# A change to a kernel

A Trainium2 kernel in Tile. Each change is traced through the code before it is run; then its result is given, and at the end why.

## The inputs

From the reference program:

~~~python
D_MODEL = 1024
BATCH = 1
SEQ = 2048
DEPTH = 1
CTX_LEN = 256
GRID_W = 64
EPS = 1e-6
NEG_INF = -1e30
GDN_HEADS = 4
GDN_DK = 128
GDN_DV = 128
GDN_QKV = GDN_HEADS * (2 * GDN_DK + GDN_DV)
GDN_WIDTH = GDN_HEADS * GDN_DV
SHORT_CONV = 5
CHUNK = 64
ATT_HEADS = 8
ATT_KV_HEADS = 2
ATT_GROUP = ATT_HEADS // ATT_KV_HEADS
ATT_HD = 64
ATT_WIDTH = ATT_HEADS * ATT_HD
ATT_KV_WIDTH = ATT_KV_HEADS * ATT_HD
WINDOW = 128
ATT_BLOCK = 128
ROPE_BASE = 10000.0
AXIS_DIM = ATT_HD // 2
STATE_SIZES = (GDN_QKV, 2 * GDN_HEADS, 2 * GDN_HEADS, ATT_KV_WIDTH, ATT_KV_WIDTH)
REST_SIZES = (GDN_WIDTH, ATT_WIDTH, ATT_WIDTH, D_MODEL, D_MODEL)
N_STATE = GDN_QKV + 4 * GDN_HEADS + 2 * ATT_KV_WIDTH
N_IN = N_STATE + GDN_WIDTH + 2 * ATT_WIDTH + 2 * D_MODEL
kernel_name = 'hybrid_gdn_swa_prefix_dit'
_drawn_inputs = setup_inputs
def setup_inputs(seed: int = 0) -> dict:
    key = jax.random.key(seed)
    ks = jax.random.split(key, 18)
    f32 = jnp.float32
    def nrm(k, shape, s):
        return jax.random.normal(k, shape, f32) * s
    x = nrm(ks[0], (BATCH, SEQ, D_MODEL), 1.0)
    c = nrm(ks[1], (BATCH, D_MODEL), 1.0)
    ctx = nrm(ks[2], (BATCH, CTX_LEN, D_MODEL), 1.0)
    c_ctx = nrm(ks[3], (D_MODEL,), 1.0)
    norm_w = 1.0 + nrm(ks[4], (DEPTH, D_MODEL), 0.02)
    w_mod = nrm(ks[5], (DEPTH, D_MODEL, 3 * D_MODEL), 0.5 * D_MODEL ** -0.5)
    b_mod = nrm(ks[6], (DEPTH, 3 * D_MODEL), 0.01)
    w_in = nrm(ks[7], (DEPTH, D_MODEL, N_IN), D_MODEL ** -0.5)
    conv_w = nrm(ks[8], (DEPTH, SHORT_CONV, GDN_QKV), SHORT_CONV ** -0.5)
    a_log = jnp.log(jax.random.uniform(ks[9], (DEPTH, 2, GDN_HEADS), f32, 1.0, 16.0))
    dt = jnp.exp(jax.random.uniform(ks[10], (DEPTH, 2, GDN_HEADS), f32, math.log(1e-3), math.log(1e-1)))
    dt_bias = dt + jnp.log(-jnp.expm1(-dt))
    gdn_norm_w = 1.0 + nrm(ks[11], (DEPTH, GDN_DV), 0.02)
    q_norm_w = 1.0 + nrm(ks[12], (DEPTH, ATT_HD), 0.02)
    k_norm_w = 1.0 + nrm(ks[13], (DEPTH, ATT_HD), 0.02)
    sink = nrm(ks[14], (DEPTH, ATT_HEADS), 0.5)
    w_proj_a = nrm(ks[15], (DEPTH, GDN_WIDTH, D_MODEL), GDN_WIDTH ** -0.5)
    w_proj_b = nrm(ks[16], (DEPTH, ATT_WIDTH, D_MODEL), ATT_WIDTH ** -0.5)
    w_out = nrm(ks[17], (DEPTH, D_MODEL, D_MODEL), D_MODEL ** -0.5)
    return {'x': x, 'c': c, 'ctx': ctx, 'c_ctx': c_ctx, 'norm_w': norm_w, 'w_mod': w_mod,
            'b_mod': b_mod, 'w_in': w_in, 'conv_w': conv_w, 'a_log': a_log, 'dt_bias': dt_bias,
            'gdn_norm_w': gdn_norm_w, 'q_norm_w': q_norm_w, 'k_norm_w': k_norm_w, 'sink': sink,
            'w_proj_a': w_proj_a, 'w_proj_b': w_proj_b, 'w_out': w_out}
def setup_inputs(seed=0):
    import zlib
    import numpy as np
    out = dict(_drawn_inputs(seed))
    spreads = {}
    factors = {'ctx': 7.737,
     'c_ctx': 3.769,
     'norm_w': 8.0,
     'b_mod': 8.0,
     'a_log': 3.843,
     'gdn_norm_w': 8.0,
     'q_norm_w': 8.0,
     'k_norm_w': 8.0,
     'sink': 8.0}
    for name, (base, spread) in spreads.items():
        noise = np.random.default_rng([zlib.crc32(name.encode()), seed]).standard_normal(out[name].shape)
        drawn = base * np.exp(spread * noise) if base else spread * noise
        out[name] = jnp.asarray(drawn.astype(out[name].dtype))
    for name, factor in factors.items():
        out[name] = (out[name] * factor).astype(out[name].dtype)
    return out
~~~

## The kernel

This version passes the check below. Parts that the changes do not touch are left out, as marked.

~~~python
from contextlib import ExitStack, nullcontext
import numpy as np
import concourse.bass as bass
import concourse.tile as tile
from concourse import mybir
F32 = mybir.dt.float32
F32R = mybir.dt.float32r
BF16 = mybir.dt.bfloat16
AF = mybir.ActivationFunctionType
ALU = mybir.AluOpType
AX = mybir.AxisListType
PSUM = bass.MemoryType.PSUM
DRAM = bass.MemoryType.DRAM
L, LC, D = 2048, 256, 1024
KT = D // 128
NB, NCB = L // 128, LC // 128
NC = NB + NCB
H = 4
EPS = 1e-6
C_ST, C_QB = 1536, 2320
C_ZA, C_ZB, C_GA, C_GB = 1808, 2832, 3344, 4368
NST = 272
VB, SB, KB = 1, 1, 1
def f32(ap):
    return ap.bitcast(F32)
def hybrid(tc, ins, out, dbg=None, upto=9):
    nc = tc.nc
    V, S, G, T = nc.vector, nc.scalar, nc.gpsimd, nc.tensor
    ctx = ExitStack()
    with ctx:
        _hybrid(ctx, tc, nc, V, S, G, T, ins, out, dbg, upto)
def _hybrid(ctx, tc, nc, V, S, G, T, ins, out, dbg, upto):
    dma = nc.sync.dma_start
    adma = nc.scalar.dma_start
    dram = ctx.enter_context(tc.tile_pool(name="dram", bufs=1, space=DRAM))
    cst = ctx.enter_context(tc.tile_pool(name="cst", bufs=1))
    pers = ctx.enter_context(tc.tile_pool(name="pers", bufs=1))
    def dscr(name, shape, dt=F32):
        return dram.tile(shape, dt, name=name)
    def mem(tag):
        if dbg is not None:
            print("MEM", tag, tile.free_sbuf_bytes_per_partition(tc))
    def dump(name, t):
        if dbg is not None and name in dbg:
            dma(dbg[name], t)
    ident = cst.tile([128, 128], F32, name="ident")
    dma(ident, ins["k_mats"][0])
    identr = cst.tile([128, 128], F32R, name="identr")
    V.tensor_copy(identr, ident)
    w_in = ins["w_in"][0]
    expo = cst.tile([128, 2], F32, name="expo")
    V.memset(expo[:, 0:1], -0.5)
    V.memset(expo[:, 1:2], 0.5)
    def rsq(o, x, j=0):
        G.tensor_tensor(o, x, expo[:, j:j + 1].to_broadcast(list(x.shape)), op=ALU.pow)
    modA = pers.tile([128, KT, 2], F32, name="modA")
    modB = pers.tile([128, KT, 2], F32, name="modB")
    silc = pers.tile([128, KT, 2], F32, name="silc")
    bg = pers.tile([128, NC, 16], F32, name="bg")
    al = pers.tile([128, 8], F32, name="al")
    dtb = pers.tile([128, 8], F32, name="dtb")
    rstd = pers.tile([128, NC], F32, name="rstd")
    beta = pers.tile([128, NC, 8], F32, name="beta")
    g = pers.tile([128, NC, 8], F32, name="g")
    ghi = pers.tile([128, NC, 8], F32R, name="ghi")
    glo = pers.tile([128, NC, 8], F32R, name="glo")
# ... lines 67 to 92 left out
    def hpool(name, groups):
        p = tc.tile_pool(name=name, bufs=1, side="right", reuse_waits="tile")
        hpools.append(p)
        p_ = p.__enter__()
        for gi in groups:
            n = LC if gi == 4 else 512
            hh[gi] = p_.tile([128, KT, n], F32R, name=f"hh{gi}", tag=f"hh{gi}")
            hl[gi] = p_.tile([128, KT, n], F32R, name=f"hl{gi}", tag=f"hl{gi}")
        return p_
# ... lines 102 to 105 left out
    def psum_phase(side, **banks):
        if pst[side]:
            pst[side][0].__exit__(None, None, None)
            pst[side] = None
        if banks:
            pst["n"] += 1
            pool = tc.tile_pool(name=f"ps{pst['n']}", bufs=1, space=PSUM, side=side, reuse_waits="tile")
            pst[side] = (pool, pool.__enter__(), banks)
            for tag, n in banks.items():
                pst[side][1].tile([128, 1024 if tag == "sc" else 512], F32, name=f"{tag}_", tag=tag, bufs=n)
    def psum(tag, shape, dt=F32, name=None):
        _, p, banks = pst["left" if tag in pst["left"][2] else "right"]
        return p.tile(shape, dt, name=name or tag, tag=tag, bufs=banks[tag])
    def acc(shape, dt=F32, name="acc"):
        return psum("acc", shape, dt, name)
    psum_phase("left", acc=3)
    psum_phase("right", hps=4, kt=1)
    def hsrc(c):
        if c < NCB:
            return hh[4][:, :, c * 128:c * 128 + 128], hl[4][:, :, c * 128:c * 128 + 128]
        b = c - NCB
        o = (b % 4) * 128
        return hh[b // 4][:, :, o:o + 128], hl[b // 4][:, :, o:o + 128]
    def scalars1():
# ... lines 130 to 133 left out
        V.tensor_scalar(beta, beta, 1.0, None, op0=ALU.add)
        V.reciprocal(beta, beta)
        buf = py.tile([128, 516], F32, name="spb", tag="y", bufs=4)
# ... lines 137 to 139 left out
        S.activation(e, e, AF.Exp, scale=-1.0)
        V.tensor_scalar(d, e, 2.0, None, op0=ALU.add)
        V.reciprocal(d, d)
        V.tensor_tensor(e, e, d, op=ALU.mult)
        V.tensor_tensor(d, e, e, op=ALU.mult)
        p = py.tile([128, 512], F32, name="spp", tag="cacc")[:, 0:144].rearrange("p (c n) -> p c n", n=8)
# ... lines 146 to 149 left out
        V.tensor_tensor(p, p, e, op=ALU.mult)
        V.tensor_scalar(xx, xx, 0.0, None, op0=ALU.max)
        V.scalar_tensor_tensor(p, p, 2.0, xx, op0=ALU.mult, op1=ALU.add)
        V.tensor_tensor(g, p, al.unsqueeze(1).to_broadcast(sh), op=ALU.mult)
        V.tensor_copy(ghi, g)
        V.tensor_tensor(glo, g, f32(ghi), op=ALU.subtract)
    def decays(pool, matr, c, le, ge):
        dps = psum("gps", [128, H, 128], name="dps")
        n = 0
        for d, m in ((0, le), (1, ge)):
            for gx in (ghi, glo):
                gm = (pool.tile([128, H, 128], F32R, name="gm", bufs=2) if n < 2 else pb.tile([128, H, 128], F32R, name="gm", tag="dtl", bufs=1) if n == 2 else pb.tile([128, H, 128], F32R, name="gm", tag="st"))
# ... lines 162 to 169 left out
        dt = pb.tile([128, H, 128], F32, name="dt", tag="o")
        S.activation(dt, dps, AF.Exp)
        adma(Dsp[c], dt)
    def mod_gate(pool, ones):
        for n in range(2):
            cs_ = slice(2 * D + n * 512, 2 * D + n * 512 + 512)
            gacc = pool.tile([128, 512], F32, name="gacc", bufs=1)
            for k in range(KT):
                wm = pool.tile([128, 512], F32, name="wmg", bufs=2)
# ... lines 179 to 186 left out
            grow = ev.tile([1, 512], F32, name="grow", tag="rt")
# ... lines 188 to 192 left out
    def weights(src, kt, by_act=False):
        wh = wq.tile([128, KT, 128], F32R, name="wh")
        wl = wq.tile([128, KT, 128], F32R, name="wl")
        for k in range(0, kt, 4):
            wr = wq.tile([128, 4, 128], F32, name="wr", bufs=2)
            dma(wr, src[k * 128:(k + 4) * 128].rearrange("(k p) c -> p k c", p=128))
            if by_act:
                S.copy(wh[:, k:k + 4], wr)
            else:
                G.tensor_scalar(wh[:, k:k + 4], wr, 1.0, 1.0, op0=ALU.mult, op1=ALU.mult)
            V.tensor_tensor(wl[:, k:k + 4], wr, f32(wh[:, k:k + 4]), op=ALU.subtract)
        return wh, wl
    ORDER = [8, 9, 10, 11, 4, 5, 6, 7]
    if True:
        px_ = tc.tile_pool(name="p0x", bufs=4, reuse_waits="tile")
        px = px_.__enter__()
        pm_ = tc.tile_pool(name="p0m", bufs=1, side="right", reuse_waits="tile")
        pm = pm_.__enter__()
        rows = pm.tile([40, 128], F32, name="rows")
# ... lines 212 to 216 left out
        craw = pm.tile([128, 40], F32, name="craw")
# ... lines 218 to 220 left out
        ct = pm.tile([128, KT, 2], F32, name="ct")
        S.activation(ct, cc_, AF.Tanh, scale=0.5)
        V.scalar_tensor_tensor(ct, ct, 1.0, cc_, op0=ALU.add, op1=ALU.mult)
        V.tensor_scalar(silc, ct, 0.5, None, op0=ALU.mult)
        sil4 = pm.tile([128, KT, 4], F32R, name="sil4")
        V.tensor_copy(sil4[:, :, 0:2], silc)
        V.tensor_tensor(sil4[:, :, 2:4], silc, f32(sil4[:, :, 0:2]), op=ALU.subtract)
        sel = pm.tile([4, 2], F32, name="sel")
        V.tensor_tensor(sel, ident[0:4, 0:2], ident[0:4, 2:4], op=ALU.add)
        def load_x(c):
            xt = px.tile([128, D], F32, name="xt")
            src = ins["ctx"][0, c * 128:(c + 1) * 128] if c < NCB else ins["x"][0, (c - NCB) * 128:(c - NCB + 1) * 128]
            dma(xt, src)
            return xt
        def norm_x(c, xt):
            ss = px.tile([128, 2], F32, name="ss")
            for j in range(2):
                junk = px.tile([128, 512], BF16, name="junk", bufs=1)
# ... lines 239 to 241 left out
                else:
                    junk2 = px.tile([128, 512], BF16, name="junk2", bufs=1)
# ... lines 244 to 250 left out
        modT = pm.tile([128, 16, 2], F32, name="modT")
        for j in range(2):
            mps = [psum("acc" if n == 0 else "hps", [4, 512], name=f"mps{n}") for n in range(2)]
            for k in range(KT):
                wm = pm.tile([128, D], F32, name="wm", bufs=7)
                wm_dma = dma(wm, ins["w_mod"][0, k * 128:(k + 1) * 128, j * D:j * D + D])
                wmh = pm.tile([128, D], F32R, name="wmh", bufs=2)
                wml = pm.tile([128, D], F32R, name="wml", bufs=2)
# ... lines 259 to 268 left out
            mrow = pm.tile([4, D], F32, name="mrow", tag="wm", bufs=7)
# ... lines 270 to 280 left out
        def make_h(xts, hi, lo, cc):
            n = len(xts) * 128
            for k in range(0, KT, 2):
                h32 = px.tile([128, 2, 256], F32, name="h32", bufs=2)
                for i in range(2):
                    ps = psum("hps", [128, 512])
                    for j, xt in enumerate(xts):
                        T.transpose(ps[:, j * 128:(j + 1) * 128], xt[:, (k + i) * 128:(k + i + 1) * 128], ident)
                    S.activation(h32[:, i, :n], ps[:, :n], AF.Identity, scale=modA[:, k + i, cc:cc + 1],
                                 bias=modB[:, k + i, cc:cc + 1])
                G.tensor_scalar(hi[:, k:k + 2], h32[:, :, :n], 1.0, 1.0, op0=ALU.mult, op1=ALU.mult)
                V.tensor_tensor(lo[:, k:k + 2], h32[:, :, :n], f32(hi[:, k:k + 2]), op=ALU.subtract)
# ... lines 293 to 295 left out
        pa_ = tc.tile_pool(name="p1a", bufs=2, side="right", reuse_waits="tile")
        pa = pa_.__enter__()
        pw_ = tc.tile_pool(name="p1w", bufs=1, side="right", reuse_waits="tile")
        pw = pw_.__enter__()
        make_h(pre, hh[4], hl[4], 1)
        def tm_weights(col, n):
            wh = pw.tile([128, KT, NST], F32R, name="wh", tag="wh")
            wl = pw.tile([128, KT, NST], F32R, name="wl", tag="wl")
            for k in range(KT):
                wr = pw.tile([128, NST], F32, name="wr", tag="wr", bufs=3)
                dma(wr[:, :n], w_in[k * 128:(k + 1) * 128, col:col + n])
                S.copy(wh[:, k, :n], wr[:, :n])
                V.tensor_tensor(wl[:, k, :n], wr[:, :n], f32(wh[:, k, :n]), op=ALU.subtract)
            return wh[:, :, :n], wl[:, :, :n]
        def tm_dense(c, wh, wl, n):
            ps = acc([128, 512], name="tmps")
            xh, xl = hsrc(c)
            for k in range(KT):
                T.matmul(ps[:, :n], lhsT=xh[:, k], rhs=wh[:, k], start=k == 0, stop=False)
                T.matmul(ps[:, :n], lhsT=xl[:, k], rhs=wh[:, k], start=False, stop=False)
                T.matmul(ps[:, :n], lhsT=xh[:, k], rhs=wl[:, k], start=False, stop=k == KT - 1)
            return ps[:, :n]
# ... lines 318 to 322 left out
        def norm_w(pool, nm):
            wn = pool.tile([128, 2, 64], F32, name="wn", bufs=1)
            with tc.issue_after(wm_dma.ins):
                dma(wn[:, 0], ins[nm].to_broadcast([128, 64]))
            x, y = (wn[:, j].rearrange("p (a h f) -> p a h f", a=2, h=2) for j in range(2))
            G.tensor_copy(y[:, :, 0], x[:, :, 1])
            G.tensor_copy(y[:, :, 1], x[:, :, 0])
            return wn
        wn = norm_w(pa, "k_norm_w")
        def qk_norm_rope(pool, bufs, ps, nh, c, wn):
            ps = ps.rearrange("p (h d) -> p h d", d=64)
            sq = pool.tile([128, 4, 64], F32, name="sq", tag="sq", bufs=bufs)
            S.activation(sq[:, :nh], ps, AF.Square)
            ss = pool.tile([128, 4], F32, name="ssn", bufs=bufs)
# ... lines 337 to 339 left out
            xn = pool.tile([128, 4, 64], F32, name="xn", bufs=bufs)[:, :nh]
# ... lines 341 to 345 left out
            cw = pool.tile([128, 2, 64], F32, name="cw", bufs=bufs)
# ... lines 347 to 349 left out
            t2 = pool.tile([128, 4, 64], F32, name="t2", tag="sq", bufs=bufs)[:, :nh]
# ... lines 351 to 358 left out
        def state_pair(c, pss):
            vst = pa.tile([128, 2, 2, 2, 64], F32R, name="vst", bufs=VB)
            sq = pa.tile([128, 4, 64], F32, name="sq", bufs=SB)
# ... lines 362 to 368 left out
            ss = pa.tile([128, 4], F32, name="ssn")
# ... lines 370 to 372 left out
            xn = pa.tile([128, 4, 64], F32, name="xn", bufs=SB)
# ... lines 374 to 379 left out
            else:
                cw = pa.tile([128, 2, 2, 64], F32, name="cw")
# ... lines 382 to 384 left out
                t2 = pa.tile([128, 4, 64], F32, name="t2", tag="sq", bufs=SB)
# ... lines 386 to 394 left out
            kh = pa.tile([128, 4, 2, 2, 64], F32R, name="kh", bufs=KB)
# ... lines 396 to 398 left out
            ks = pa.tile([128, 2, 2, 2, 128], F32, name="ks", bufs=KB)
# ... lines 400 to 407 left out
        def q_block(pool, c, hv, ps, wn):
            y = qk_norm_rope(pool, 2, ps, 4, c, wn)
            qh = pb.tile([128, 4, 2, 64], F32R, name="qh", tag="st")
            S.copy(qh[:, :, 0], y)
            V.tensor_tensor(qh[:, :, 1], y, f32(qh[:, :, 0]), op=ALU.subtract)
            kt = psum("zt", [128, 4, 128], F32R)
            for h in range(4):
                T.transpose(kt[:, h], qh[:, h].rearrange("p x d -> p (x d)"), identr)
            qs = pb.tile([128, 4, 128], F32, name="qs", tag="o")
            S.copy(qs, f32(kt))
            adma(Qsp[c - NCB, :, hv * 4:hv * 4 + 4], qs)
        mem("p1a")
        state_pair(0, [tm_dense(c, wh, wl, NST) for c in range(NCB)])
        for gi in range(8):
# ... lines 422 to 429 left out
            if gi == 7:
                px_.__exit__(None, None, None)
                wq_ = tc.tile_pool(name="wts", bufs=2, reuse_waits="tile")
# ... lines 433 to 439 left out
    pers2_ = tc.tile_pool(name="pers2", bufs=1)
    pers2 = pers2_.__enter__()
    mats = pers2.tile([128, 5, 128], F32, name="mats")
    dma(mats, ins["k_mats"][1:6].rearrange("m p c -> p m c"))
    le, ge, gt, lt, ones = (mats[:, j] for j in range(5))
    br = pers2.tile([128, NC, 8], F32, name="br")
    brs = pers2.tile([128, NC, 8], F32, name="brs")
    npre = pers2.tile([128, NC, 8], F32, name="npre")
    suf = pers2.tile([128, NC, 8], F32, name="suf")
    tot = pers2.tile([128, NC, 8], F32, name="tot")
    ssk = pers2.tile([128, NC, H], F32, name="ssk")
    rk2 = pers2.tile([128, NC, H], F32, name="rk2")
    rin = pers2.tile([128, NC, H], F32, name="rin")
    alpha = pers2.tile([128, NB, H], F32, name="alpha")
    cw = pers2.tile([128, 12, 5], F32, name="cw")
    def fm_dense(ps, w, xh, xl, kt=KT):
        wh, wl = w
        for k in range(kt):
            T.matmul(ps, lhsT=wh[:, k], rhs=xh[:, k], start=k == 0, stop=False)
            T.matmul(ps, lhsT=wh[:, k], rhs=xl[:, k], start=False, stop=False)
            T.matmul(ps, lhsT=wl[:, k], rhs=xh[:, k], start=False, stop=k == kt - 1)
    def scalars2(pool):
# ... lines 462 to 470 left out
        V.tensor_tensor(brs, br, suf, op=ALU.mult)
        for j in range(2):
            ps = psum("zt", [72, 128])
            T.transpose(ps, br[:, j * 9:j * 9 + 9].rearrange("p c d -> p (c d)"), ident)
            bt = pool.tile([72, 128], F32, name="bt", tag="st")
# ... lines 476 to 478 left out
    ev_ = tc.tile_pool(name="ev", bufs=2, reuse_waits="tile")
    ev = ev_.__enter__()
    py_ = tc.tile_pool(name="p1y", bufs=2, reuse_waits="tile")
    py = py_.__enter__()
    pb_ = tc.tile_pool(name="p1b", bufs=2, reuse_waits="tile")
# ... lines 484 to 487 left out
    def conv(y, m, n):
        a = py.tile([128, 512], F32, name="cacc")[:, :n]
        S.activation(a, y[:, 0:n], AF.Copy, scale=cw[:, m, 0:1])
        for t in range(1, 5):
            V.scalar_tensor_tensor(a, y[:, t:t + n], cw[:, m, t:t + 1], a, op0=ALU.mult, op1=ALU.add)
        S.activation(y[:, 0:n], a, AF.Tanh, scale=0.5)
        last_conv[0] = V.scalar_tensor_tensor(a, y[:, 0:n], 1.0, a, op0=ALU.add, op1=ALU.mult)
        return a
    def decay_of(h, c0, nn):
        dt = pb.tile([128, 4, 128], F32, name="dtl", bufs=1)[:, :nn]
        dma(dt, Dsp[c0:c0 + nn, :, h].rearrange("c p i -> p c i"))
        return dt
    def spill_blocks(d, t, c0, nn, h):
        for b in range(2):
            r = slice(b * 64, b * 64 + 64)
            dma(Nsp[d][c0:c0 + nn, h, b].rearrange("c r i -> r c i"), t[r, :, r])
        dma(offsp[d][c0:c0 + nn, :, h].rearrange("c r i -> r c i"), t[64:128, :, 0:64])
    def finish(m, z, c0, n):
# ... lines 506 to 510 left out
        if m < 4:
            dma(qTsp[h, :, b0 * 128:b0 * 128 + n], z)
            kT = pb.tile([128, 4, 128], F32, name="kTl", tag="st")
# ... lines 514 to 519 left out
        if m < 8:
            dt = decay_of(h, c0, nn)
            for j in range(nn):
                junk = pb.tile([128, 128], BF16, name="junk", bufs=1)
# ... lines 524 to 528 left out
            p = pb.tile([128, 4, 128], F32, name="p", tag="o")[:, :nn]
# ... lines 530 to 534 left out
        if m >= 4:
            st = pb.tile([128, 4, 128], F32, name="st")[:, :nn]
            S.copy(st, ps[:, :nn])
            spill((ksp if m < 8 else vsp)[c0:c0 + nn, :, h], st)
        if 4 <= m < 8:
# ... lines 540 to 542 left out
            pt = pb.tile([128, 4, 128], F32, name="pt", tag="o")[:, :nn]
            S.copy(pt, pps[:, :nn])
            spill_blocks(0, pt, c0, nn, h)
    def qkv(order, after, w=None, beside=()):
        w = w or weights(w_in[:, order[0] * 128:order[0] * 128 + 128], KT)
        beside = iter(beside)
        for mi, m in enumerate(order):
# ... lines 550 to 552 left out
            for si, (xh, xl, c0, n) in enumerate(segs):
                ps = acc([128, 512], name="lps")[:, :n]
                fm_dense(ps, w, xh, xl)
                y = py.tile([128, 516], F32, name="y", bufs=4)
# ... lines 557 to 589 left out
    dc_ = tc.tile_pool(name="decay", bufs=1, side="right", reuse_waits="tile")
    dc = dc_.__enter__()
    def all_decays():
        matr = ev.tile([128, 4, 128], F32R, name="matr", tag="rt")[:, 0:2]
        V.tensor_copy(matr, mats[:, 2:4])
        scalars1()
        for c in range(NC):
            decays(dc, matr, c, le, ge)
            yield
# ... lines 599 to 603 left out
    def q_pass(pool):
        wn = norm_w(pool, "q_norm_w")
        for hv in range(2):
            wh = pool.tile([128, KT, 256], F32R, name="qwh", bufs=1)
            wl = pool.tile([128, KT, 256], F32R, name="qwl", bufs=1)
            col = C_QB + hv * 256
            for k in range(0, KT, 2):
                wr = wq.tile([128, 2, 256], F32, name="wrq", tag="wr")
# ... lines 612 to 618 left out
    with tc.tile_pool(name="q_pass", bufs=2, side="right", reuse_waits="tile") as pq:
# ... lines 620 to 623 left out
    bs_ = tc.tile_pool(name="base", bufs=1, side="right", reuse_waits="tile")
    bs = bs_.__enter__()
    def runs(chunks):
        out = []
        for i, c in enumerate(chunks):
            if out and c == out[-1][1] + out[-1][2]:
                out[-1][2] += 1
            else:
                out.append([i, c, 1])
        return out
    def base(si, npool, pool, fr, bk):
        n = 8 * len(fr)
        h1 = max(32, n)
        N = npool.tile([128, 64, 64], F32, name="N")
        nb = npool.tile([128, 64], F32, name="nb")
# ... lines 639 to 653 left out
        A = N[0:h1 + n]
        for m in range(1, 63):
            tmp = pool.tile([128, 1376], F32, name="btmp")
# ... lines 657 to 673 left out
    def base4(fr, bk):
        N = bs2.tile([128, 64, 64], F32, name="N")
        nb = bs2.tile([128, 64], F32, name="nb")
        buf = bs2.tile([128, 1376], F32, name="btmp")
        X = buf[:, 0:1024].rearrange("p (r s) -> p r s", s=16)
# ... lines 679 to 699 left out
        for d, chunks in ((0, fr), (1, bk)):
            for ci, c in enumerate(chunks):
                for q in range(4):
                    p0 = q * 32 + d * 16 + ci * 8
                    dma(X4sp[d, ci, q], X[p0:p0 + 8])
    def rest(ev, m, by_act):
        col, dst, mm = ((C_ZA, zasp, m) if m < 4 else (C_ZB, zbsp, m - 4) if m < 8 else
                        (C_GA, gasp, m - 8) if m < 16 else (C_GB, gbsp, m - 16))
        w = weights(w_in[:, col + mm * 128:col + mm * 128 + 128], KT, by_act)
        return w, dst, mm
    def rest_run(ev, job, m, gi):
        w, dst, mm = job
        ps = acc([128, 512], name="rps")
        fm_dense(ps, w, hh[gi], hl[gi])
        t = ev.tile([128, 512], F32, name="rt", bufs=2)
        S.activation(t, ps, AF.Tanh, scale=0.5)
        if m < 8:
            V.scalar_tensor_tensor(t, t, 1.0, ps, op0=ALU.add, op1=ALU.mult)
        (dma if m < 8 else adma)(dst[gi][mm], t)
    BESIDE = 15
    PACE = -1
    NWO = 5
    LAT = lambda *cs: [NCB + c for c in cs]
# ... lines 723 to 725 left out
    psum_phase("right", mg0=1, mg1=1, og=1, gd0=1, gd1=1)
    def gates(ms, gis, beside=(), by_act=False):
        beside = iter(beside)
        job = rest(ev, ms[0], by_act)
        for i, m in enumerate(ms):
            for j, gi in enumerate(gis):
                rest_run(ev, job, m, gi)
                if j == 0:
                    nxt = rest(ev, ms[i + 1], by_act) if i + 1 < len(ms) else None
                    next(beside, None)
            job = nxt
    bs2_ = tc.tile_pool(name="base2", bufs=1, reuse_waits="tile")
    bs2 = bs2_.__enter__()
    with tc.tile_pool(name="gate", bufs=1, reuse_waits="tile") as gp:
        gates(list(range(24)), (2, 3), mod_gate(gp, ones), by_act=True)
    LAST = (LAT(14, 15), LAT(0, 1))
    for si, (fr, bk, np_) in enumerate((([0, 1] + LAT(*range(0, 6)), [0, 1] + LAT(*range(10, 16)), bs),
# ... lines 743 to 752 left out
    def paced(i):
        return tc.issue_after(units_done[i]) if 0 <= i < len(units_done) else nullcontext()
    def att_consts(pool):
        kc = pool.tile([128, 2, 2, LC], F32R, name="kc")
        for h in range(2):
            dma(f32(kc[:, h]), Ksp[h, :, :, 0:LC].rearrange("x p t -> p x t"))
        vc = pool.tile([128, NCB, 2, 128], F32R, name="vc")
        dma(f32(vc), Vsp[0:NCB].rearrange("c p h x -> p c h x"))
        band = pool.tile([128, 9, 128], F32, name="band", bufs=1)
# ... lines 762 to 765 left out
        sk = pool.tile([128, 2, 8], F32, name="sk")
# ... lines 767 to 769 left out
    def attention(pool, big, blocks, cc):
        kc, vc, sk, band = cc
        def queries(n):
            lo_b, hi_b = max(n - 1, 0), min(n + 1, NB - 1)
            nw_ = hi_b - lo_b + 1
            W = nw_ * 128
            t0 = (NCB + lo_b) * 128
            qT = pool.tile([128, 8, 128], F32R, name="qT")
            dma(f32(qT), Qsp[n])
            kw = big.tile([128, 2, 2, 384], F32R, name="kw")
            for h in range(2):
                dma(f32(kw[:, h, :, :W]), Ksp[h, :, :, t0:t0 + W].rearrange("x p t -> p x t"))
            vw = pool.tile([128, 3, 2, 128], F32R, name="vw", bufs=2)
            dma(f32(vw[:, :nw_]), Vsp[NCB + lo_b:NCB + hi_b + 1].rearrange("c p h x -> p c h x"))
            return kw, vw, qT, nw_
        def scores(n, kv, qq):
            kw, vw, qT, nw_ = qq
            W = nw_ * 128
            p = big.tile([128, 4, 640], F32, name="pr", bufs=3)
            sm = pool.tile([128, 4, 4], F32, name="sm", bufs=3)
            for h in range(4):
                ps = psum("sc", [128, 1024])
                o = 512 - W
                hd = kv * 4 + h
                q = qT[:, hd]
                T.matmul(ps[:, o:512], lhsT=q, rhs=kw[:, kv, 0, :W], start=True, stop=False)
                T.matmul(ps[:, o:512], lhsT=q, rhs=kw[:, kv, 1, :W], start=False, stop=True)
                T.matmul(ps[:, 512:768], lhsT=q, rhs=kc[:, kv, 0], start=True, stop=False)
                T.matmul(ps[:, 512:768], lhsT=q, rhs=kc[:, kv, 1], start=False, stop=True)
                s_ = p[:, h, :W + 256]
                b0 = 128 if n == 0 else 640 if n == NB - 1 else 0
# ... lines 801 to 803 left out
            es = pool.tile([128, 4], F32, name="es")
# ... lines 805 to 812 left out
        def weighted(n, kv, qq, p):
            kw, vw, qT, nw_ = qq
            szb = pool.tile([64, 4, 128], F32, name="szb", bufs=1)
            gate = lambda t: t[n // 4][kv * 2:kv * 2 + 2, :, n % 4 * 128:n % 4 * 128 + 128].rearrange(
                "m (e d) t -> d (m e) t", e=2)
            dma(szb, gate(zbsp))
            av = psum("av", [128, 4, 128])
            nk = nw_ + NCB
            for kb in range(nk):
                pt = psum("pt", [128, 4, 128])
                for h in range(4):
                    T.transpose(pt[:, h], p[:, h, kb * 128:kb * 128 + 128], ident)
                ph = big.tile([128, 4, 128], F32R, name="ph")
                S.copy(ph, pt)
                pl = pool.tile([128, 4, 128], F32R, name="pl")
                V.tensor_tensor(pl, pt, f32(ph), op=ALU.subtract)
                v = vw[:, kb, kv] if kb < nw_ else vc[:, kb - nw_, kv]
                T.matmul(av, lhsT=v, rhs=ph, start=kb == 0, stop=False)
                last = T.matmul(av, lhsT=v, rhs=pl, start=False, stop=kb == nk - 1)
            units_done.append(last.ins)
            t = pool.tile([64, 4, 128], F32, name="avt", bufs=1)
            S.copy(t, av[64:128])
            V.tensor_tensor(t, av[0:64], t, op=ALU.add)
            G.tensor_tensor(t, t, szb, op=ALU.mult)
# ... lines 837 to 839 left out
        def start(i):
            n, kv = units[i]
            if n not in qs:
                qs[n] = queries(n)
            pr[i] = scores(n, kv, qs[n])
        AHEAD = 2
        for i in range(AHEAD):
            start(i)
        for i, (n, kv) in enumerate(units):
            if i + AHEAD < len(units):
                start(i + AHEAD)
            weighted(n, kv, qs[n], pr.pop(i))
    def in_step(products):
        first = None
        for h in range(H):
            for p in products:
                with tc.issue_after(first.ins) if first else nullcontext():
                    i = p(h)
                first = i
    def merge(pool, cs):
        hs = range(H)
        Xs, offs, tp = [], [], []
        for d, c in enumerate(cs):
            X = pool.tile([128, H, 128], F32, name=f"mx{d}", bufs=2)
            G.memset(X, 0.0)
            if c in LAST[d]:
                x4 = pool.tile([128, 4, H, 16], F32, name="x4")
                for b in range(2):
                    bs_ = slice(b * 64, b * 64 + 64)
                    for q in range(4):
                        dma(x4[bs_, q], X4sp[d, LAST[d].index(c), q, b::2].rearrange("h r s -> r h s"))
                    G.tensor_copy(X[bs_, :, bs_].rearrange("p h (s q) -> p h s q", q=4),
                                  x4[bs_].rearrange("p q h s -> p h s q"))
            else:
                for b in range(2):
                    dma(X[b * 64:b * 64 + 64, :, b * 64:b * 64 + 64], Xsp[d][c][:, b].rearrange("h r c -> r h c"))
            off = pool.tile([128, H, 64], F32, name=f"moff{d}", bufs=2)
            dma(off[64:128], offsp[d][c])
            Xs.append(X)
            offs.append(off)
        for d in range(2):
            tps = psum(f"mg{d}", [128, H, 128], name="mtp")
            for h in hs:
                if d == 0:
                    T.transpose(tps[:, h], Xs[0][:, h], ident)
                else:
                    T.transpose(tps[:, h, 64:128], Xs[1][64:128, h], ident[64:128, 64:128])
            tp.append(tps)
        brb = [br[:, c, d * 4:d * 4 + 4].unsqueeze(2).to_broadcast([128, H, 64]) for d, c in enumerate(cs)]
        y0, y1 = offs[0], pool.tile([128, H, 64], F32, name="my1")
        W, X = pool.tile([128, H, 128], F32, name="mw", bufs=2), Xs[1]
        S.copy(W, tp[0])
        V.tensor_tensor(y1[64:128], tp[1][64:128, :, 64:128], brb[1][64:128], op=ALU.mult)
        yps = [psum(f"mg{d}", [128, H, 128], name="myp") for d in range(2)]
        in_step([lambda h: T.matmul(yps[0][0:64, h, 0:64], lhsT=offs[0][64:128, h], rhs=W[64:128, h, 64:128],
                                    start=True, stop=True),
                 lambda h: T.matmul(yps[1][64:128, h, 0:64], lhsT=offs[1][64:128, h], rhs=y1[64:128, h],
                                    start=True, stop=True)])
        V.tensor_tensor(y0[0:64], yps[0][0:64, :, 0:64], brb[0][0:64], op=ALU.mult)
        S.copy(y1[0:64], yps[1][64:128, :, 0:64])
        eps_ = [psum(f"mg{d}", [128, H, 128], name="mep") for d in range(2)]
        in_step([lambda h: T.matmul(eps_[0][0:64, h, 0:64], lhsT=Xs[0][0:64, h, 0:64], rhs=y0[0:64, h],
                                    start=True, stop=True),
                 lambda h: T.matmul(eps_[1][64:128, h, 0:64], lhsT=y1[0:64, h], rhs=X[0:64, h, 0:64],
                                    start=True, stop=True)])
        S.activation(W[0:64, :, 64:128], eps_[0][0:64, :, 0:64], AF.Copy, scale=-1.0)
        S.activation(X[64:128, :, 0:64], eps_[1][64:128, :, 0:64], AF.Copy, scale=-1.0)
        return W, X
    def scan_consts(pool):
        gw = pool.tile([128, 1], F32, name="gw")
        dma(gw, ins["gdn_norm_w"][0].rearrange("(p o) -> p o", o=1))
        V.tensor_scalar(gw, gw, 0.5, None, op0=ALU.mult)
        al2 = pool.tile([128, NB, H], F32, name="al2")
        V.tensor_tensor(al2, alpha, alpha, op=ALU.mult)
        V.tensor_scalar(al2, al2, 1.0 / 128, None, op0=ALU.mult)
        return gw, al2
    def finalize(pool, b, o, cs, d):
        gw, al2 = cs
        ss = pool.tile([128, H], F32, name="fss", bufs=2)
        for h in range(H):
            junk = pool.tile([128, 128], BF16, name="fjunk")
# ... lines 921 to 925 left out
        V.tensor_tensor(o, o, ss.unsqueeze(2).to_broadcast([128, H, 128]), op=ALU.mult)
        sza = pool.tile([128, H, 128], F32, name="sza", bufs=2)
        dma(sza, zasp[b // 4][:, :, b % 4 * 128:b % 4 * 128 + 128].rearrange("h p t -> p h t"))
        def rest():
            ps = psum(f"mg{1 - d}", [128, H, 128], name="fps")
            for h in range(H):
                T.transpose(ps[:, h], o[:, h], ident)
            V.scalar_tensor_tensor(sza, ps, gw, sza, op0=ALU.mult, op1=ALU.mult)
            dma(yasp[b // 4][:, :, b % 4 * 128:b % 4 * 128 + 128].rearrange("h p t -> p h t"), sza)
        return rest
    def scan(pool, pool2, cs):
        state = [None, None]
        orders = ([0, 1] + LAT(*range(NB)), [1, 0] + LAT(*range(NB - 1, -1, -1)))
        seen = set()
        late = []
        def bc(t, d, c):
            return t[:, c, d * 4:d * 4 + 4].unsqueeze(2).to_broadcast([128, H, 128])
        def chain(d, st, W):
            c = orders[d][st]
            last = st == NC - 1
            k4 = pool.tile([128, H, 128], F32, name=f"k4{d}", bufs=2)
            if not last:
                dma(k4, ksp[c])
            x = pool.tile([128, H, 128], F32, name=f"x{d}", bufs=2)
# ... lines 950 to 952 left out
            if S0 is not None:
                kT4 = pool.tile([128, H, 128], F32, name=f"kT{d}")
                dma(kT4, kTsp[:, :, c * 128:(c + 1) * 128].rearrange("h p t -> p h t"))
                ps = psum(f"gd{d}", [128, H, 128], name="ksps")
                for h in range(H):
                    T.matmul(ps[:, h], lhsT=kT4[:, h], rhs=S0[:, h], start=True, stop=True)
                for h in range(H):
                    V.scalar_tensor_tensor(x[:, h], ps[:, h], npre[:, c, d * 4 + h:d * 4 + h + 1], x[:, h],
                                           op0=ALU.mult, op1=ALU.add)
            vps = psum(f"gd{d}", [128, H, 128], name="vps")
            for h in range(H):
                T.matmul(vps[:, h], lhsT=W[:, h], rhs=x[:, h], start=True, stop=True)
            if not last:
                v3 = pool.tile([128, H, 128], F32, name=f"v3{d}")
                V.tensor_tensor(v3, vps, bc(brs, d, c), op=ALU.mult)
            v2 = None
            if c >= NCB:
                v2 = pool.tile([128, H, 128], F32, name=f"v2{d}", bufs=2)
                for h in range(H):
                    S.activation(v2[:, h], vps[:, h], AF.Copy, scale=br[:, c, d * 4 + h:d * 4 + h + 1])
            if not last:
                sps = psum(f"gd{d}", [128, H, 128], name="sps")
                for h in range(H):
                    T.matmul(sps[:, h], lhsT=k4[:, h], rhs=v3[:, h], start=True, stop=True)
                S1 = pool.tile([128, H, 128], F32, name=f"S{d}", bufs=2)
                if S0 is None:
# ... lines 979 to 985 left out
        def output(d, st, S0, v2):
            c = orders[d][st]
            b = c - NCB
            qT4 = pool2.tile([128, H, 128], F32, name=f"qT{d}", bufs=2)
            dma(qT4, qTsp[:, :, b * 128:(b + 1) * 128].rearrange("h p t -> p h t"))
            qd = pool2.tile([128, H, 128], F32, name=f"qd{d}", bufs=2)
            dma(qd, QDsp[b])
            sgn = 1 if d == 0 else -1
            G.affine_select(qd, qd, pattern=[[0, H], [sgn, 128]], base=0, channel_multiplier=-sgn,
                            compare_op=ALU.is_ge, fill=0.0)
            aps = psum("og", [128, H, 128], name="aps")
            for h in range(H):
                T.matmul(aps[:, h], lhsT=qT4[:, h], rhs=S0[:, h], start=True, stop=True)
            oa = pool2.tile([128, H, 128], F32, name=f"oa{d}", bufs=2)
            if b in seen:
# ... lines 1001 to 1004 left out
            else:
                V.tensor_tensor(oa, aps, bc(npre, d, c), op=ALU.mult)
            ops_ = psum("og", [128, H, 128], name="ops")
            for h in range(H):
                T.matmul(ops_[:, h], lhsT=qd[:, h], rhs=v2[:, h], start=True, stop=True)
            V.tensor_tensor(oa, ops_, oa, op=ALU.subtract)
            if b in seen:
                late.append((b, oa, d))
            else:
                dma(osp[b], oa.rearrange("p h d -> p (h d)"))
                seen.add(b)
        W = merge(pool, [orders[d][0] for d in range(2)])
        for st in range(NC):
# ... lines 1018 to 1020 left out
            if st + 1 < NC:
                W = merge(pool, [orders[d][st + 1] for d in range(2)])
# ... lines 1023 to 1029 left out
    with tc.tile_pool(name="scan", bufs=1, side="right", reuse_waits="tile") as scp:
        scl_ = tc.tile_pool(name="scan2", bufs=1, reuse_waits="tile")
        scl = scl_.__enter__()
        cs = scan_consts(scl)
        gates(list(range(4)), (1, 0))
        with tc.high_priority(tc.cur_priority):
            scan(scp, scl, cs)
        gates(list(range(4, BESIDE)), (1, 0))
# ... lines 1038 to 1040 left out
    def proj_w():
        wp.extend([hA.tile([128, 4, D], F32R, name=f"wp{x}", tag=f"h{x}{a}") for x in "hl"] for a in range(2))
        for j in range(2):
            cs_ = slice(j * 512, j * 512 + 512)
            for a, nm in enumerate(("w_proj_a", "w_proj_b")):
                wh, wl = wp[a]
                for k in range(4):
                    wr = wq.tile([128, 512], F32, name="wpr", tag="wr", bufs=2)
                    dma(wr, ins[nm][0, k * 128:k * 128 + 128, cs_])
                    S.copy(wh[:, k, cs_], wr)
                    G.tensor_tensor(wl[:, k, cs_], wr, f32(wh[:, k, cs_]), op=ALU.subtract)
            yield
    def load_y(pool, gi):
        yy = []
        for src, po, tags in ((yasp, wq, ("wh", "wl")), (ybsp, pool, ("ybh", "ybl"))):
            hs, ls = [], []
            for k in range(4):
                if k % 2 == 0:
                    yh = po.tile([128, 2, 512], F32R, name="yh", tag=tags[0])
                    yl = po.tile([128, 2, 512], F32R, name="yl", tag=tags[1])
                yr = wq.tile([128, 512], F32, name="yr", tag="wr", bufs=2)
                dma(yr, src[gi][k])
                S.copy(yh[:, k % 2], yr)
                V.tensor_tensor(yl[:, k % 2], yr, f32(yh[:, k % 2]), op=ALU.subtract)
                hs.append(yh[:, k % 2])
                ls.append(yl[:, k % 2])
            yy.append((hs, ls))
        return yy
    def project(pool, wp, gi, yy=None, first=-99):
        yy = yy or load_y(pool, gi)
        for m in range(KT):
            i = first + m
            us = []
            ms = slice(m * 128, m * 128 + 128)
            for j, tsp in enumerate((gasp, gbsp)):
                ps = acc([128, 512], name="pps")
                (wh, wl), (hs, ls) = wp[j], yy[j]
                with paced(i):
                    for k in range(4):
                        T.matmul(ps, lhsT=wh[:, k, ms], rhs=hs[k], start=k == 0, stop=False)
                        T.matmul(ps, lhsT=wh[:, k, ms], rhs=ls[k], start=False, stop=False)
                        T.matmul(ps, lhsT=wl[:, k, ms], rhs=hs[k], start=False, stop=k == 3)
                if j == 0:
                    t = ev.tile([128, 512], F32, name="ta", tag="rt", bufs=2)
                else:
                    t = pool.tile([128, 512], F32, name="tb")
                dma(t, tsp[gi][m])
                V.scalar_tensor_tensor(t, t, 1.0, ps, op0=ALU.add, op1=ALU.mult)
                us.append(t)
            (V if gi == 3 else G).tensor_tensor(us[0], us[0], us[1], op=ALU.add)
            dma(ysp[gi][:, m], us[0])
# ... lines 1092 to 1095 left out
    al_ = tc.tile_pool(name="attl", bufs=2, reuse_waits="tile")
    al = al_.__enter__()
    ar_ = tc.tile_pool(name="attr", bufs=2, side="right", reuse_waits="tile")
    ar = ar_.__enter__()
    attention(al, ar, [4 * gi + j for gi in (1, 2, 0, 3) for j in range(4)], att_consts(al))
    gates(list(range(BESIDE, 24)), (1, 0))
    wp = []
    halves = proj_w()
    with tc.tile_pool(name="proj", bufs=2, reuse_waits="tile") as pj:
# ... lines 1105 to 1118 left out
    with tc.tile_pool(name="p4r", bufs=2, side="right", reuse_waits="tile") as pr4, \
            tc.tile_pool(name="p4", bufs=2, reuse_waits="tile") as p4:
        halves = [2 * gi + j for gi in (1, 2, 0, 3) for j in range(2)]
        def load_half(i):
            pool = pr4 if i % 2 == 0 else p4
            yh = pool.tile([128, KT, 256], F32R, name=f"yh{i % 2}", bufs=1)
            yl = pool.tile([128, KT, 256], F32R, name=f"yl{i % 2}", bufs=1)
            for k in range(0, KT, 2):
                yr = pr4.tile([128, 2, 256], F32, name="yq")
                adma(yr, ysp[halves[i] // 2][:, k:k + 2, halves[i] % 2 * 256:halves[i] % 2 * 256 + 256])
                S.copy(yh[:, k:k + 2], yr)
                V.tensor_tensor(yl[:, k:k + 2], yr, f32(yh[:, k:k + 2]), op=ALU.subtract)
            return yh, yl
        woh, wol = [], []
        with tc.high_priority(tc.cur_priority - p_last):
            yy = load_half(0)
            for k in range(KT):
                if k < NWO:
                    pool = pr4 if k < 2 else p4
                    woh.append(pool.tile([128, D], F32R, name=f"woh{k}", bufs=1))
                    wol.append(pool.tile([128, D], F32R, name=f"wol{k}", bufs=1))
                else:
                    if (k - NWO) % 2 == 0:
                        wo4 = hA.tile([128, 4, D], F32R, name="wo4", tag=("hh0", "hl0")[(k - NWO) // 2])
                    woh.append(wo4[:, (k - NWO) % 2 * 2])
                    wol.append(wo4[:, (k - NWO) % 2 * 2 + 1])
                for n in range(2):
                    ns = slice(n * 512, n * 512 + 512)
                    wr = pr4.tile([128, 512], F32, name="wor", bufs=4)
                    adma(wr, ins["w_out"][0, k * 128:(k + 1) * 128, ns])
                    S.copy(woh[k][:, ns], wr)
                    G.tensor_tensor(wol[k][:, ns], wr, f32(woh[k][:, ns]), op=ALU.subtract)
        gbc = p4.tile([128, D], F32, name="gbc", bufs=1)
        dma(gbc, gsp.to_broadcast([128, D]))
        for i, hb in enumerate(halves):
            yh, yl = load_half(i) if i else yy
            tiles = [(tb, n, acc([128, 512], name="ops")) for tb in range(2) for n in range(2)]
            def products(tb, n, ps, ks):
                sl = slice(tb * 128, tb * 128 + 128)
                ns = slice(n * 512, n * 512 + 512)
                for k in ks:
                    T.matmul(ps, lhsT=yh[:, k, sl], rhs=woh[k][:, ns], start=k == 0, stop=False)
                    T.matmul(ps, lhsT=yh[:, k, sl], rhs=wol[k][:, ns], start=False, stop=False)
                    T.matmul(ps, lhsT=yl[:, k, sl], rhs=woh[k][:, ns], start=False, stop=k == KT - 1)
# ... lines 1163 to 1165 left out
            for tb, n, ps in tiles:
# ... lines 1167 to 1169 left out
                if n == 0:
                    xr = p4.tile([128, D], F32, name="xr")
                    dma(xr, ins["x"][0, b * 128:(b + 1) * 128])
                t = p4.tile([128, 512], F32, name="og")
# ... lines 1174 to 1185 left out
def constants():
# ... lines 1187 to 1192 left out
    cols = np.tile(np.arange(64, dtype=np.float32), L // 64)
# ... lines 1194 to 1200 left out
_INS = ["x", "c", "ctx", "c_ctx", "norm_w", "w_mod", "b_mod", "w_in", "conv_w", "a_log", "dt_bias",
        "gdn_norm_w", "q_norm_w", "k_norm_w", "sink", "w_proj_a", "w_proj_b", "w_out"]
def kernel(**inputs):
# ... lines 1204 to 1209 left out
    for n, a in host.items():
        arrays[f"in_{n}_dram"] = a
        aps[n] = nc.dram_tensor(f"in_{n}_dram", a.shape, mybir.dt.from_np(a.dtype), kind="ExternalInput").ap()
    o = nc.dram_tensor("out_0_dram", (1, L, D), F32, kind="ExternalOutput").ap()
# ... lines 1214 to 1218 left out
~~~

## The check

Each version is built for the chip and then run in the instruction-level simulator with its race detector on. The run must end, and the outputs must be finite and agree with the reference within bounds. A version can fail by a data race, a semaphore race, a deadlock, NaN or inf, wrong values, a read of memory that it has not written, or a refusal by the build. The simulator fills memory that was never written with NaN and refuses most reads of bytes that still belong to an earlier tile. Tile gives a tile its slot at its first write; tiles of one tag take their slots in the order in which the code first writes them, while other ready work may be reordered; a deadlock over slots is found when the kernel is built.

## Change 1, to the kernel above

~~~diff
--- before.py
+++ after.py
@@ -858,7 +858,7 @@
                 first = i
     def merge(pool, cs):
         hs = range(H)
-        Xs, offs, tp = [], [], []
+        Xs, offs = [], []
         for d, c in enumerate(cs):
             X = pool.tile([128, H, 128], F32, name=f"mx{d}", bufs=2)
             G.memset(X, 0.0)
@@ -877,19 +877,18 @@
             dma(off[64:128], offsp[d][c])
             Xs.append(X)
             offs.append(off)
-        for d in range(2):
-            tps = psum(f"mg{d}", [128, H, 128], name="mtp")
-            for h in hs:
-                if d == 0:
-                    T.transpose(tps[:, h], Xs[0][:, h], ident)
-                else:
-                    T.transpose(tps[:, h, 64:128], Xs[1][64:128, h], ident[64:128, 64:128])
-            tp.append(tps)
+        lo, up = slice(0, 64), slice(64, 128)
+        tlo = psum("mg0", [128, H, 64], name="mtp")
+        tup = psum("mg1", [128, 2, H, 64], name="mtp")
+        in_step([lambda h: T.transpose(tup[:, 1, h], Xs[1][up, h], ident[up, up]),
+                 lambda h: T.transpose(tlo[:, h], Xs[0][lo, h], ident[lo, lo]),
+                 lambda h: T.transpose(tup[:, 0, h], Xs[0][up, h], ident[up, up])])
         brb = [br[:, c, d * 4:d * 4 + 4].unsqueeze(2).to_broadcast([128, H, 64]) for d, c in enumerate(cs)]
         y0, y1 = offs[0], pool.tile([128, H, 64], F32, name="my1")
         W, X = pool.tile([128, H, 128], F32, name="mw", bufs=2), Xs[1]
-        S.copy(W, tp[0])
-        V.tensor_tensor(y1[64:128], tp[1][64:128, :, 64:128], brb[1][64:128], op=ALU.mult)
+        S.copy(W[:, :, up], tup[:, 0])
+        S.copy(W[:, :, lo], tlo)
+        V.tensor_tensor(y1[up], tup[up, 1], brb[1][up], op=ALU.mult)
         yps = [psum(f"mg{d}", [128, H, 128], name="myp") for d in range(2)]
         in_step([lambda h: T.matmul(yps[0][0:64, h, 0:64], lhsT=offs[0][64:128, h], rhs=W[64:128, h, 64:128],
                                     start=True, stop=True),
@@ -1031,10 +1030,10 @@
         scl_ = tc.tile_pool(name="scan2", bufs=1, reuse_waits="tile")
         scl = scl_.__enter__()
         cs = scan_consts(scl)
-        gates(list(range(4)), (1, 0))
+        gates(list(range(4)), (1, 0), by_act=True)
         with tc.high_priority(tc.cur_priority):
             scan(scp, scl, cs)
-        gates(list(range(4, BESIDE)), (1, 0))
+        gates(list(range(4, BESIDE)), (1, 0), by_act=True)
         mem("r1b")
         scl_.__exit__(None, None, None)
     bs2_.__exit__(None, None, None)
~~~

### Trace

1. The diff, hunk by hunk.
 - `merge` list line: `tp` disappears, and `Xs, offs` stay.
 - Transposes: the two [128, H, 128] tiles in `mg0` and `mg1` become `tlo` [128, 4, 64] in `mg0` and `tup` [128, 2, 4, 64] in `mg1`. Twelve transposes run through `in_step`, and the names `lo` and `up` are new.
 - Evacuation: `S.copy(W, tp[0])` splits into two copies, and the `y1` product reads `tup[up, 1]`.
 - `gates(range(4))` and `gates(range(4, BESIDE))` gain `by_act=True`, which touches `wh`, `wl` and `wr` in pool `wq`.

2. Size and slots. `tlo` is 4*64*4 = 1024 bytes per partition and `tup` is 2*4*64*4 = 2048 bytes, exactly one bank. `psum_phase("right", mg0=1, mg1=1, ...)` opened each tag with a 512-word tile, so both fit. SBUF tiles keep their shapes, so no space sum is needed.

3. Are the transposed values the same? Before, `tps[p, h, c] = X0[c, h, p]` for c in 0..127. Columns 0..63 come from rows 0..63 of X0, and columns 64..127 from rows 64..127.
 - `tlo[:, h]` transposes `Xs[0][lo, h]`, a [64, 128] input with identity [64, 64], giving [128, 64]: the old columns 0..63.
 - `tup[:, 0, h]` transposes `Xs[0][up, h]`, giving the old columns 64..127. `W[:, :, up]` takes it and `W[:, :, lo]` takes `tlo`. All 128 columns of W are written for h = 0 and for h = 3 alike.
 - `tup[:, 1, h]` equals the old `tps[:, h, 64:128]` of direction 1, and `tup[up, 1]` is [64, 4, 64], the shape of `y1[up]` and of `brb[1][up]`.
 The zeros of the off-diagonal blocks still arrive through the `G.memset(X, 0.0)` that precedes the loads, so `W[64:128, h, 0:64]` remains zero as in the old full transpose.

4. Operand legality. Operands start at partition 0 or 64, with K = 64 and M = 128. Input and identity start on the same partition in each transpose: `up` with `ident[up, up]`, `lo` with `ident[lo, lo]`. Outputs start at partition 0. The product into `y1[up]` has one PSUM input and one SBUF input, all from partition 64. Nothing on GpSimd touches PSUM.

5. Do two row tiles write one bank at once? The Trainium skill's PSUM page says that writes from different row tiles of one tiling mode into one bank × quadrant collide, and the Tile layer gives two TensorE instructions queue order only. Issue order is up1, lo0, up0 for h = 0, then the same for h = 1, 2 and 3. Rows 64..127 write only `tup` (bank `mg1`), and rows 0..63 write only `tlo` (bank `mg0`). Neighbours from differing row tiles therefore always aim at different banks. Putting `Xs[0][lo]` into `tup` would have broken this, and the code does not.

6. Slot handoffs between differing row tiles. The earlier owner of `mg1` can be `eps_[1]`, computed from rows 0..63; the earlier owner of `mg0` can be `eps_[0]`, also rows 0..63. Each is read by an `S.activation(..., scale=-1.0)`, and its release follows that read. The first transpose into the reused slot waits for the release, so the earlier matmuls are complete. Afterwards `yps[0]` (rows 64..127 into `mg0`) follows the copy of `tlo`, and `yps[1]` follows both readers of `tup`. `finalize`'s `fps` tile in `mg{1-d}` is read by its `V.scalar_tensor_tensor` before release, which closes that handoff too.

7. Do ScalarE and VectorE collide in the `mg1` bank? `S.copy(W[:, :, up], tup[:, 0])` reads all quadrants, and the `y1` product reads quadrants 2 and 3 of the same bank. Previously the two reads were in separate banks, so this is a new pairing, and two reads do collide on the chip. Both go through the one tile `tup`, and the tracker serializes two engines on one bank within a tensor. `vps` in `chain` is a printed instance of the same sharing: VectorE makes `v3` and ScalarE makes `v2` from it. The order becomes copy, then product.

8. Does a read overlap PE writes to `tup`? The last transpose in order is `tup[:, 0, 3]`, which the `up` copy needs. TensorE matmuls complete in program order, so `tup[:, 1, 3]` is complete as well, and nothing writes `tup` afterwards. The `y1` product follows under the same bank tracking.

9. Accumulation bits. A transpose that clears the bank's bits leaves the data of its neighbours in place, and no transpose here accumulates. Interleaving halves 0 and 1 of `tup` loses nothing.

10. Can `in_step` close a cycle? It adds issue edges in code order on TensorE, and each `p(h)` must return an object with `.ins`; a transpose is a matmul on this engine, and the page for the builder does not show its return value separately. At h = 0 the chain needs `mg1`, then `mg0`. Both are freed by readers of tiles earlier in code order: `eps_` through ScalarE, `fps` through VectorE. Neither release needs a transpose of this merge. Then `yps[0]` needs `W[64:128, h, 64:128]` and the freed `mg0`, supplied by the two copies, which need the transposes and a free `mw` slot, and that slot is freed by matmuls earlier in code order. All edges point forward. The loop lines of `scan` are partly omitted.

11. Names. `tp` has no remaining use in `merge`. `lo` and `up` are assigned before the lambdas run and are not rebound. `y0`, `off` and `brb` keep their writers.

12. `by_act=True`. `weights` then runs `S.copy(wh[:, k:k + 4], wr)` in place of the GpSimd multiply by 1.0, followed by the same `wl` subtraction from `f32(wh)`. The earlier gates call with `by_act=True` uses this exact path to F32R. The hi/lo pair still sums to the weight whatever the rounding. `wh`, `wl` and `wr` keep their tags and order; the ScalarE copy needs only a load and free slots, and those slots are freed by earlier matmuls and subtractions. It adds no later-to-earlier dependency.

13. Weighing. No fault was found in values, space, row tiles or slot order. The riskiest new access is the pair of engines reading `tup` in one bank; it closes because both reads name one tile, which bank tracking serializes. Next is the row-tile mix, closed by `tlo` living in `mg0` alone. The residual doubt lies in scheduler behaviour around the ScalarE load and the unseen scan lines. The forecast is a pass.

Verdict before the run: it passes the check (chance of passing: 88 in 100).

### Result

The version passed the check. It also gave the right result on a Trainium2 chip.

## Why change 1 passed

A near version failed with a data race:

~~~text
PsumBankConflict: PSUM bank conflict (core 0): PE WRITE(mtp_10182) and the earlier PE WRITE(mtp_10182) both use PSUM bank 3, partitions 0-31, and nothing orders them: the earlier instruction is PE instruction #4653 and engine PE is only synchronized with PE instructions through #4619. PSUM collision: two Tensor Engine matmuls from different row tiles (stationary operands at SBUF partitions 0 and 64, tiling mode 64x128) write the same PSUM bank quadrant (partitions 0-127 and 0-127) without ordering. The PE array runs different row tiles of one tiling mode concurrently; on trn2 this is NRT error 1004 (PSUM_COLLISION) at 4 or more fp32 columns per matmul and silently wrong sums at 1-2 columns.
[cut]
~~~

From that version to this one:

~~~diff
--- before.py
+++ after.py
@@ -878,14 +878,16 @@
             Xs.append(X)
             offs.append(off)
-        tp = [psum(f"mg{d}", [128, H, 128], name="mtp") for d in range(2)]
         lo, up = slice(0, 64), slice(64, 128)
-        in_step([lambda h: T.transpose(tp[0][:, h, lo], Xs[0][lo, h], ident[lo, lo]),
-                 lambda h: T.transpose(tp[1][:, h, up], Xs[1][up, h], ident[up, up])])
-        in_step([lambda h: T.transpose(tp[0][:, h, up], Xs[0][up, h], ident[up, up])])
+        tlo = psum("mg0", [128, H, 64], name="mtp")
+        tup = psum("mg1", [128, 2, H, 64], name="mtp")
+        in_step([lambda h: T.transpose(tup[:, 1, h], Xs[1][up, h], ident[up, up]),
+                 lambda h: T.transpose(tlo[:, h], Xs[0][lo, h], ident[lo, lo]),
+                 lambda h: T.transpose(tup[:, 0, h], Xs[0][up, h], ident[up, up])])
         brb = [br[:, c, d * 4:d * 4 + 4].unsqueeze(2).to_broadcast([128, H, 64]) for d, c in enumerate(cs)]
         y0, y1 = offs[0], pool.tile([128, H, 64], F32, name="my1")
         W, X = pool.tile([128, H, 128], F32, name="mw", bufs=2), Xs[1]
-        S.copy(W, tp[0])
-        V.tensor_tensor(y1[64:128], tp[1][64:128, :, 64:128], brb[1][64:128], op=ALU.mult)
+        S.copy(W[:, :, up], tup[:, 0])
+        S.copy(W[:, :, lo], tlo)
+        V.tensor_tensor(y1[up], tup[up, 1], brb[1][up], op=ALU.mult)
         yps = [psum(f"mg{d}", [128, H, 128], name="myp") for d in range(2)]
         in_step([lambda h: T.matmul(yps[0][0:64, h, 0:64], lhsT=offs[0][64:128, h], rhs=W[64:128, h, 64:128],
~~~

The weak point is which bank each half-height transpose writes. `Xs[0][lo, h]` has its rows at SBUF partition 0, while `Xs[0][up, h]` and `Xs[1][up, h]` start at 64, so they form different row tiles. `in_step` gives only issue order on TensorE. The rule, from the Trainium skill's PSUM page and repeated by the message, is that different row tiles of one tiling mode must not write one bank × quadrant unordered.

Here `tlo = psum("mg0", ...)` receives only the `lo` transposes, and `tup = psum("mg1", ...)` receives both `up` sets. Where a slot passes between row tiles, the previous tile's ScalarE or VectorE reader stands between the writes.

The near version wrote `tp[0][:, h, lo]` from partition 0 and then `tp[0][:, h, up]` from partition 64. The message shows two PE writes to one tile, `mtp_10182`, in bank 3, with stationary operands at partitions 0 and 64 and nothing ordering them. `tp[0]` is the only `mtp` tile written from both, so that is the tile; which `h` values met is not printed. Separate columns did not help, since the rule goes by bank and quadrant. The kernel before the change used the full 128 rows of `Xs[0][:, h]` for that tile, so no second row tile wrote it.

The trace in hindsight. The forecast was right. Step 5 decided it: it names the row-tile rule, keeps 0..63 in `mg0` and 64..127 in `mg1`, and says that putting `Xs[0][lo]` into `tup` would break it. Step 6 closes the slot handoffs. 

Step 13 ranked the ScalarE and VectorE reads of `tup` as riskiest and the row-tile mix second; the near version's run failed on the second. Step 10 rested partly on left-out `scan` lines and on an unprinted return value of `T.transpose`; the build and the pass settle both for this version. The chip's right result supports the bank separation there too.

To carry over. When a full-height TensorE transpose or matmul is split into halves starting at partitions 0 and 64, list the row tile and PSUM bank of each write: issue order and disjoint columns do not protect a bank × quadrant written by both, whereas a separate bank per row tile, or a completed reader between them, does.
